# A change to a kernel

A Trainium2 kernel in Tile for eight cores. Each change is traced through the code before it is run; then its result is given, and at the end why.

## The inputs

From the reference program:

~~~python
D_MODEL = 1024
BATCH = 1
SEQ = 1024
DEPTH = 1
N_SB_HEADS = 8
SB_HEAD_DIM = 64
SB_WIDTH = N_SB_HEADS * SB_HEAD_DIM
POOL_WINDOWS = (2, 4, 8, 16)
N_POOL_GROUPS = len(POOL_WINDOWS)
POOL_GROUP_DIM = 128
POOL_WIDTH = N_POOL_GROUPS * POOL_GROUP_DIM
MIX_WIDTH = SB_WIDTH + POOL_WIDTH
IN_PROJ_WIDTH = 3 * SB_WIDTH + POOL_WIDTH
Q_BLOCK = 128
N_EXPERT_GROUPS = 4
EXPERTS_PER_GROUP = 4
N_EXPERTS = N_EXPERT_GROUPS * EXPERTS_PER_GROUP
TOP_K_IN_GROUP = 2
EXPERT_HIDDEN = 512
DEEPNORM_ALPHA = (2.0 * DEPTH) ** 0.25
DEEPNORM_BETA = (8.0 * DEPTH) ** -0.25
LN_EPS = 1e-5
N_MOD = 6
kernel_name = "hybrid_stickbreak_pool_hmoe_deepnorm_adaln"
_drawn_inputs = setup_float32
def setup_float32(seed: int = 0) -> dict:
    key = jax.random.key(0)
    ks = jax.random.split(key, 20)
    f32 = jnp.float32
    n = lambda k, shape, s: jax.random.normal(k, shape, f32) * s
    d = D_MODEL
    w_in = n(ks[4], (DEPTH, d, IN_PROJ_WIDTH), d ** -0.5)
    v_cols = jnp.zeros((IN_PROJ_WIDTH,), f32).at[2 * SB_WIDTH:3 * SB_WIDTH].set(1.0)
    w_in = w_in * (1.0 + (DEEPNORM_BETA - 1.0) * v_cols)
    return {
        "x": n(ks[0], (BATCH, SEQ, d), 1.0),
        "c": n(ks[1], (BATCH, d), 1.0),
        "w_ada": n(ks[2], (DEPTH, d, N_MOD * d), 0.1 * d ** -0.5),
        "b_ada": n(ks[3], (DEPTH, N_MOD * d), 0.01),
        "w_in": w_in,
        "w_pool": n(ks[5], (DEPTH, N_POOL_GROUPS, POOL_GROUP_DIM, POOL_GROUP_DIM), POOL_GROUP_DIM ** -0.5),
        "pool_scale": 1.0 + n(ks[6], (DEPTH, POOL_WIDTH), 0.05),
        "w_out": n(ks[7], (DEPTH, MIX_WIDTH, d), DEEPNORM_BETA * MIX_WIDTH ** -0.5),
        "ln1_g": 1.0 + n(ks[8], (DEPTH, d), 0.02),
        "ln1_b": n(ks[9], (DEPTH, d), 0.02),
        "w_router_group": n(ks[10], (DEPTH, d, N_EXPERT_GROUPS), d ** -0.5),
        "b_router_group": n(ks[11], (DEPTH, N_EXPERT_GROUPS), 0.01),
        "w_router_expert": n(ks[12], (DEPTH, d, N_EXPERTS), d ** -0.5),
        "b_router_expert": n(ks[13], (DEPTH, N_EXPERTS), 0.01),
        "w_gate": n(ks[14], (DEPTH, N_EXPERTS, d, EXPERT_HIDDEN), d ** -0.5),
        "w_up": n(ks[15], (DEPTH, N_EXPERTS, d, EXPERT_HIDDEN), DEEPNORM_BETA * d ** -0.5),
        "w_down": n(ks[16], (DEPTH, N_EXPERTS, EXPERT_HIDDEN, d), DEEPNORM_BETA * EXPERT_HIDDEN ** -0.5),
        "ln2_g": 1.0 + n(ks[17], (DEPTH, d), 0.02),
        "ln2_b": n(ks[18], (DEPTH, d), 0.02),
    }
def setup_float32(seed=0):
    import zlib
    import numpy as np
    out = dict(_drawn_inputs(seed))
    spreads = {}
    factors = {'b_ada': 6.167,
     'pool_scale': 3.402,
     'ln1_g': 24.574,
     'ln1_b': 23.372,
     'b_router_group': 200.0,
     'b_router_expert': 200.0,
     'ln2_g': 23.757,
     'ln2_b': 23.998,
     'w_router_expert': 19.226,
     'w_router_group': 6.523,
     'w_gate': 5.814,
     'w_up': 5.431,
     'w_down': 5.434}
    for name, (base, spread) in spreads.items():
        noise = np.random.default_rng([zlib.crc32(name.encode()), seed]).standard_normal(out[name].shape)
        drawn = base * np.exp(spread * noise) if base else spread * noise
        out[name] = __import__('jax').numpy.asarray(drawn.astype(out[name].dtype))
    for name, factor in factors.items():
        out[name] = (out[name] * factor).astype(out[name].dtype)
    return out
def setup_inputs():
    return {k: jnp.asarray(v).astype(jnp.bfloat16) for k, v in setup_float32(0).items()}
~~~

## The kernel

This version passes the check below.

~~~python
import numpy as np
import concourse.bass as bass
from concourse import mybir
from concourse.libnrt import TRN2_NUM_CORES_PER_NODE, PhysicalAddress, get_dma_mask_from_physical, logical_to_physical_core_id
F32 = mybir.dt.float32
F16 = mybir.dt.float16
BF = mybir.dt.bfloat16
U32 = mybir.dt.uint32
ACT = mybir.ActivationFunctionType
OP = mybir.AluOpType
AX = mybir.AxisListType
ALPHA = 2.0 ** 0.25
EPS = 1e-5
GROUPS = [list(range(8))]
CAP = 40
def _to_rank0(logical, node):
    me = logical_to_physical_core_id(logical, node, trn_type="TRN2")
    dst = logical_to_physical_core_id(logical - logical % 8, node, trn_type="TRN2")
    return me, dst, get_dma_mask_from_physical(me, dst)
def input_shard_spec():
    ax = ("core_a", "core_b", "hbm")
    return {
        "x": (None, ax, None),
        "c": (None, ax),
        "w_ada": (None, ax, None),
    }
def _pool_consts():
    b = np.zeros((4, 128, 3, 128), np.float32)
    for g, w in enumerate((2, 4, 8, 16)):
        for t in range(128):
            for s in range(128):
                if 0 <= t - s < w:
                    b[g, s, 0, t] = 1.0 / w
                    b[g, s, 2, t] = 1.0 / min(t + 1, w)
                if 0 <= t + 128 - s < w:
                    b[g, s, 1, t] = 1.0 / w
            b[g, t, 0, t] -= 1.0
            b[g, t, 2, t] -= 1.0
    return b.astype(np.float16)
def kernel(tc, ins, outs):
    from contextlib import ExitStack
    nc = tc.nc
    V, S, T, G, SY = nc.vector, nc.scalar, nc.tensor, nc.gpsimd, nc.sync
    pid = nc.partition_id()
    idx = np.arange(128)
    poolc = nc.inline_tensor(_pool_consts(), name="poolc")
    tri_np = np.zeros((128, 5, 128), np.float16)
    tri_np[:, 0, :] = -1.0 * (idx[:, None] >= idx[None, :])
    tri_np[:, 1, :] = -1.0
    tri_np[:, 2, :] = np.eye(128)
    tri_np[:, 3, :] = (idx[:, None] <= idx[None, :])
    tri_np[:, 4, :] = -30000.0 * (idx[:, None] >= idx[None, :])
    tric = nc.inline_tensor(tri_np, name="tric")
    eyec = nc.inline_tensor(np.eye(128, dtype=np.float32), name="eyec")
    iotac = nc.inline_tensor(np.tile(np.arange(1, CAP + 1, dtype=np.float16)[None, :], (128, 16)), name="iotac")
    misc_np = np.zeros((128, 16), np.float32)
    misc_np[:, 0:16] = np.arange(16)[None, :]
    miscc = nc.inline_tensor(misc_np, name="miscc")
    with ExitStack() as ctx:
        ep = ctx.enter_context
        cst = ep(tc.tile_pool(name="cst", bufs=1))
        wk = ep(tc.tile_pool(name="wk", bufs=2))
        wka = ep(tc.tile_pool(name="wka", bufs=4))
        big = ep(tc.tile_pool(name="big", bufs=1))
        psA = ep(tc.tile_pool(name="psA", bufs=6, space=bass.MemoryType.PSUM))
        psO = ep(tc.tile_pool(name="psO", bufs=2, space=bass.MemoryType.PSUM))
        def pst(name, shape=(128, 512), dt=F32):
            return psA.tile(list(shape), dt, name=name, tag="a")
        xo = big.tile([128, 1024], BF, name="xo")
        SY.dma_start(out=xo[:], in_=ins["x"][0])
        tri = cst.tile([128, 5, 128], F16, name="tri")
        S.dma_start(out=tri[:], in_=tric[:, :, :])
        cT = cst.tile([128, 1], BF, name="cT")
        S.dma_start(out=cT[:], in_=ins["c"].rearrange("a p -> p a"))
        wada = big.tile([128, 6144], BF, name="wada", tag="sp")
        SY.dma_start(out=wada[:, 0:2048], in_=ins["w_ada"][0, :, 0:2048])
        bad = cst.tile([48, 128], BF, name="bad")
        S.dma_start(out=bad[:], in_=ins["b_ada"].rearrange("a (t p) -> (a t) p", p=128))
        win = big.tile([128, 8, 4, 64], BF, name="win", tag="win")
        wsrc = ins["w_in"][0].rearrange("(k p) (s c) -> p k s c", p=128, c=512)
        for s in range(4):
            SY.dma_start(out=win[:, :, s, :], in_=wsrc[:, :, s, bass.ds(pid * 64, 64)])
        ident16 = tri[:, 2, :]
        idb = cst.tile([128, 128], BF, name="idb")
        G.tensor_copy(idb[:], ident16)
        half = cst.tile([128, 8], F32, name="half")
        G.memset(half[:], -0.5)
        warm = cst.tile([128, 8], F32, name="warm")
        G.memset(warm[:], 1.0)
        G.tensor_tensor(warm[:, 0:1], warm[:, 0:1], half[:, 0:1], OP.pow)
        def stats(srcs, nm, eps):
            s6 = cst.tile([128, len(srcs), 6], F32, name=nm + "s")
            mvx = cst.tile([128, 2], F32, name=nm + "m")
            rr = cst.tile([128, 1], F32, name=nm + "r")
            for h, a in enumerate(srcs):
                V.bn_stats(s6[:, h, :], a)
            V.bn_aggr(mvx[:], s6[:])
            V.tensor_scalar(rr[:], mvx[:, 1:2], eps, None, OP.add)
            G.tensor_tensor(rr[:], rr[:], half[:, 0:1], OP.pow)
            return mvx[:, 0:1], rr[:, 0:1]
        zero = cst.tile([128, 512], F16, name="zero")
        G.memset(zero[:], 0.0)
        hTs = [big.tile([128, 4, CAP, 8], BF, name="hT%d" % x) for x in range(2)]
        mu0, rr0 = stats([xo[:, 0:512], xo[:, 512:1024]], "l0", EPS)
        xn = big.tile([128, 1024], F16, name="xn", tag="xn")
        xT = big.tile([128, 8, 128], F16, name="xT", tag="xT")
        xg = [big.tile([128, 8, 4, 128], F16, name="xg%d" % h, tag="xg%d" % h) for h in range(2)]
        for h in range(2):
            V.tensor_scalar(xn[:, h * 512:(h + 1) * 512], xo[:, h * 512:(h + 1) * 512], mu0, rr0, OP.subtract, OP.mult)
            pt = pst("pt", (128, 4, 128), F16)
            for i in range(4):
                k = h * 4 + i
                T.transpose(pt[:, i, :], xn[:, k * 128:(k + 1) * 128], ident16)
            (S.copy if h else V.tensor_copy)(xT[:, h * 4:(h + 1) * 4], pt[:])
        def keep_warm(n, lhsT, rhs):
            pwm = pst("pwm")
            for i in range(n):
                T.matmul(pwm[:], lhsT, rhs, start=True, stop=True)
        cs = cst.tile([128, 1], F16, name="cs")
        S.activation(cs[:], cT[:], ACT.Silu)
        pbd = pst("pbd", (128, 48), BF)
        T.transpose(pbd[:], bad[:], idb[0:48, 0:48])
        bsc = cst.tile([128, 48], F32, name="bsc")
        V.tensor_scalar(bsc[:], pbd[:], 0.125, None, OP.mult)
        mym = cst.tile([128, 48], F32, name="mym")
        modA = cst.tile([128, 8, 16], F32, name="modA")
        modB = cst.tile([128, 8, 32], F32, name="modB")
        mp = cst.tile([128, 48], F32, name="mp")
        def matvec(t0, t1):
            pm = pst("pm")
            for t in range(t0, t1):
                T.matmul(pm[:, t:t + 1], wada[:, t * 128:(t + 1) * 128], cs[:, 0:1], start=True, stop=True)
            V.tensor_tensor(mym[:, t0:t1], pm[:, t0:t1], bsc[:, t0:t1], OP.add)
        wbot = big.tile([128, 4, 1024], BF, name="wbot")
        wtop = big.tile([128, 4, 1024], BF, name="wtop", tag="wt")
        wpl = cst.tile([64, 8, 128], BF, name="wpl")
        psc = cst.tile([128, 4], BF, name="psc")
        psc32 = cst.tile([128, 4], F32, name="psc32")
        lnr = big.tile([128, 4, 1024], BF, name="lnr")
        bm = cst.tile([128, 3, 128], F16, name="bm")
        wr = cst.tile([128, 8, 20], BF, name="wr")
        br = cst.tile([128, 20], BF, name="br")
        iot = cst.tile([128, 16, CAP], F16, name="iot")
        msc = cst.tile([128, 16], F32, name="msc")
        eye32 = cst.tile([128, 128], F32, name="eye32")
        with tc.collective(replica_groups=GROUPS, shared_outs=[xg[0][:], xg[1][:], modA[:]], sems=3) as cc:
            rA, r0, r1 = cc.sems
            matvec(0, 16)
            keep_warm(9, ident16, tri[:, 0:4, :])
            iA = cc.remote_dma_broadcast_einops(modA[:], mym[:, 0:16], remote_sem=rA, repeat="R p f -> S p R f")
            i0 = cc.remote_dma_broadcast_einops(xg[0][:].rearrange("p r k t -> p r (k t)"), xT[:, 0:4].rearrange("p k t -> p (k t)"), remote_sem=r0, repeat="R p f -> S p R f")
            i1 = cc.remote_dma_broadcast_einops(xg[1][:].rearrange("p r k t -> p r (k t)"), xT[:, 4:8].rearrange("p k t -> p (k t)"), remote_sem=r1, repeat="R p f -> S p R f")
            cc.wait_inc(rA, iA, acquire=[modA[:]])
            for t in (wada[0:1, 2048:2049], wbot[0:1, 0, 0:1], wtop[:, 0, 0:1], lnr[:, :, 0:1], wpl[0:1, 0, 0:1], bm[0:1, 0, 0:1], psc[0:1, 0:1], wr[0:1, 0, 0:5], br[0:1, 0:5], iot[0:1, 0, 0:1], msc[0:1, 0:1], eye32[0:1, 0:1]):
                src = modA[0:t.shape[0], 0, 0:1]
                if t.shape[-1] == 5:
                    src = modA[0:1, 0, 0:5]
                if len(t.shape) == 3:
                    src = modA[:, 0, 0:4].unsqueeze(2)
                V.tensor_copy(t, src)
            SY.dma_start(out=wada[:, 2048:], in_=ins["w_ada"][0, :, 2048:])
            SY.dma_start(out=bm[:], in_=poolc[bass.ds(pid // 2, 1), :, :, :].rearrange("o p a b -> p (o a) b"))
            SY.dma_start(out=wpl[:], in_=ins["w_pool"][0].rearrange("g (h c) e -> c (g h) e", c=64))
            SY.dma_start(out=psc[:], in_=ins["pool_scale"].rearrange("a (g e) -> e (a g)", e=128))
            SY.dma_start(out=wbot[:], in_=ins["w_out"][0, 512:1024, :].rearrange("(g p) n -> p g n", p=128))
            for r in range(8):
                SY.dma_start(out=wtop[16 * r:16 * r + 16], in_=ins["w_out"][0, 64 * r:64 * r + 64, :].rearrange("(h q) n -> q h n", q=16))
            V.tensor_reduce(mp[:, 0:16], modA[:].rearrange("p r t -> p t r"), AX.X, OP.add)
            cc.wait_inc(r0, i0, acquire=[xg[0][:]])
            cc.wait_inc(r1, i1, acquire=[xg[1][:]])
        V.tensor_scalar(mp[:, 8:16], mp[:, 8:16], 1.0, None, OP.add)
        sh16 = cst.tile([128, 8], F16, name="sh16")
        V.tensor_copy(sh16[:], mp[:, 0:8])
        sc1 = mp[:, 8:16]
        ws = big.tile([128, 8, 256], F16, name="ws", tag="ws")
        for k in range(8):
            if k % 3 < 2:
                V.tensor_scalar(ws[:, k], win[:, k].rearrange("p s c -> p (s c)"), sc1[:, k:k + 1], None, OP.mult)
            else:
                S.activation(ws[:, k], win[:, k].rearrange("p s c -> p (s c)"), ACT.Copy, scale=sc1[:, k:k + 1])
        pb = pst("pb")
        for j in range(2):
            for k in range(8):
                T.matmul(pb[:, j:j + 1], win[:, k, 2 * j:2 * j + 2, :].rearrange("p s c -> p (s c)"), sh16[:, k:k + 1], start=(k == 0), stop=(k == 7))
        bqk = cst.tile([128, 2], F32, name="bqk")
        V.tensor_copy(bqk[:], pb[:, 0:2])
        S.activation(warm[:, 1:2], warm[:, 0:1], ACT.Softplus)
        qT = big.tile([128, 1024], F16, name="qT")
        G.memset(qT[64:128], 0.0)
        kT = big.tile([128, 1024], F16, name="kT")
        G.memset(kT[64:128], 0.0)
        pq = [pst("pq%d" % h) for h in range(2)]
        for kh in range(2):
            for h in range(2):
                for i in range(4):
                    k = kh * 4 + i
                    T.matmul(pq[h][:], ws[:, k, 0:128], xg[kh][:, 4 * h:4 * h + 4, i, :], start=(k == 0), stop=(k == 7))
        for h in range(2):
            V.tensor_scalar(qT[0:64, h * 512:(h + 1) * 512], pq[h][0:64], bqk[0:64, 0:1], 0.125, OP.add, OP.mult)
            S.activation(kT[0:64, h * 512:(h + 1) * 512], pq[h][64:128], ACT.Identity, bias=bqk[64:128, 0:1])
        vp = big.tile([128, 8, 128], F16, name="vp")
        vpT = big.tile([128, 1024], F16, name="vpT")
        def proj_vp(h):
            pv = pst("pv")
            for k in range(8):
                T.matmul(pv[:], ws[:, k, 128:256], xg[k // 4][:, 4 * h:4 * h + 4, k % 4, :], start=(k == 0), stop=(k == 7))
            V.tensor_scalar(vpT[:, h * 512:(h + 1) * 512], pv[:], bqk[:, 1:2], None, OP.add)
        def turn_vp(h):
            pt = pst("ptv", (128, 4, 128), F16)
            for i in range(4):
                T.transpose(pt[:, i, :], vpT[:, h * 512 + i * 128:h * 512 + (i + 1) * 128], ident16)
            V.tensor_copy(vp[:, h * 4:(h + 1) * 4, :], pt[:])
        spt = big.tile([128, 4608], F16, name="spt", tag="sp")
        sst = big.tile([128, 3584], F16, name="sst", tag="ss")
        offs, n0 = {}, 0
        for h in range(2):
            for kb in range(4 * h + 4):
                offs[kb, h] = n0 - max(kb * 128, h * 512)
                n0 += (h + 1) * 512 - max(kb * 128, h * 512)
        offs2, n0 = {}, 0
        for h in range(2):
            for kb in range(4 * h + 3):
                a = max((kb + 1) * 128, h * 512)
                offs2[kb, h] = n0 - a
                n0 += (h + 1) * 512 - a
        def sp(kb, h, a, e):
            o = offs[kb, h]
            return spt[:, o + a:o + e]
        def ss(kb, h, a, e):
            o = offs2[kb, h]
            return sst[:, o + a:o + e]
        def rng(kb, h):
            lo = kb * 128
            return lo, max(lo, h * 512), (h + 1) * 512
        def logits(pz, kb, h, last):
            lo, a, e = rng(kb, h)
            o = h * 512
            dg = lo >= h * 512
            T.matmul(pz[:, a - o:], kT[:, lo:lo + 128], qT[:, a:e], start=True, stop=(last and not dg))
            if dg:
                T.matmul(pz[:, a - o:a - o + 128], ident16, tri[:, 4, :], start=False, stop=last)
        def soft(h, kbs):
            for kb in kbs:
                lo, a, e = rng(kb, h)
                pz = pst("pz")
                logits(pz, kb, h, True)
                S.activation(sp(kb, h, a, e), pz[:, a - h * 512:], ACT.Softplus)
                if kb > 0:
                    if lo >= h * 512:
                        V.tensor_copy(ss(kb - 1, h, a, a + 128), sp(kb, h, a, a + 128))
                        if a + 128 < e:
                            V.tensor_tensor(ss(kb - 1, h, a + 128, e), ss(kb, h, a + 128, e), sp(kb, h, a + 128, e), OP.add)
                    else:
                        V.tensor_tensor(ss(kb - 1, h, a, e), ss(kb, h, a, e), sp(kb, h, a, e), OP.add)
        po = [psO.tile([128, 512], F32, name="po%d" % h, tag="o") for h in range(2)]
        def weights(h, kb):
            o = h * 512
            lo, a, e = rng(kb, h)
            pz = pst("pz2")
            logits(pz, kb, h, False)
            a2 = a + 128 if lo >= o else a
            T.matmul(pz[:, a - o:], tri[:, 0, :], sp(kb, h, a, e), start=False, stop=(a2 >= e))
            if a2 < e:
                T.matmul(pz[:, a2 - o:], tri[:, 1, :], ss(kb, h, a2, e), start=False, stop=True)
            at = wka.tile([128, 512], F16, name="at")
            S.activation(at[:, a - o:], pz[:, a - o:], ACT.Exp)
            return h, kb, at
        def values(h, kb, at):
            o = h * 512
            lo, a, e = rng(kb, h)
            T.matmul(po[h][:, a - o:], vp[:, kb, :], at[:, a - o:], start=(kb == 0), stop=(kb == 4 * h + 3))
        snd = big.tile([64, 8, 128], F16, name="snd", tag="xT")
        sndp = big.tile([64, 8, 128], F16, name="sndp")
        def pool(h):
            pp = pst("pp")
            for i in range(4):
                b = h * 4 + i
                o = pp[0:64, i * 128:(i + 1) * 128]
                if b == 0:
                    T.matmul(o, vp[:, 0, 64:128], bm[:, 2, :], start=True, stop=True)
                else:
                    T.matmul(o, vp[:, b, 64:128], bm[:, 0, :], start=True, stop=False)
                    T.matmul(o, vp[:, b - 1, 64:128], bm[:, 1, :], start=False, stop=True)
            V.tensor_copy(sndp[:, h * 4:(h + 1) * 4].rearrange("p s t -> p (s t)"), pp[0:64])
        wg = big.tile([128, 2, 8, 512], BF, name="wg", tag="wg")
        wu = big.tile([128, 2, 8, 512], BF, name="wu")
        wd = big.tile([128, 2, 4, 1024], BF, name="wd")
        SY.dma_start(out=wr[:, :, 0:4], in_=ins["w_router_group"][0].rearrange("(k p) n -> p k n", p=128))
        SY.dma_start(out=wr[:, :, 4:20], in_=ins["w_router_expert"][0].rearrange("(k p) n -> p k n", p=128))
        SY.dma_start(out=br[:, 0:4], in_=ins["b_router_group"][0:1, :].to_broadcast([128, 4]))
        SY.dma_start(out=br[:, 4:20], in_=ins["b_router_expert"][0:1, :].to_broadcast([128, 16]))
        SY.dma_start(out=iot[:].rearrange("p a b -> p (a b)"), in_=iotac[:, :])
        SY.dma_start(out=msc[:], in_=miscc[:, :])
        SY.dma_start(out=eye32[:], in_=eyec[:, :])
        for t in (wg[0:1, 0, 0, 0:1], wu[0:1, 0, 0, 0:1], wd[0:1, 0, 0, 0:1]):
            V.tensor_copy(t, modA[0:1, 0, 0:1])
        for j, n in enumerate(("ln1_g", "ln1_b", "ln2_g", "ln2_b")):
            SY.dma_start(out=lnr[:, j, :], in_=ins[n][0:1, :].to_broadcast([128, 1024]))
        def load_expert(x):
            SY.dma_start(out=wg[:, x], in_=ins["w_gate"][0, bass.ds(pid + 8 * x, 1)].rearrange("o (k p) n -> p (o k) n", p=128))
            SY.dma_start(out=wu[:, x], in_=ins["w_up"][0, bass.ds(pid + 8 * x, 1)].rearrange("o (k p) n -> p (o k) n", p=128))
            SY.dma_start(out=wd[:, x], in_=ins["w_down"][0, bass.ds(pid + 8 * x, 1)].rearrange("o (k p) n -> p (o k) n", p=128))
        load_expert(0)
        G.tensor_copy(psc32[:], psc[:])
        soft(0, (3, 2, 1, 0))
        proj_vp(0)
        with tc.collective(replica_groups=GROUPS, shared_outs=[modB[:]], sems=1) as cc:
            (rB,) = cc.sems
            matvec(16, 48)
            iB = cc.remote_dma_broadcast_einops(modB[:], mym[:, 16:48], remote_sem=rB, repeat="R p f -> S p R f")
            cc.wait_inc(rB, iB, acquire=[modB[:]])
        soft(1, (7, 6, 5, 4))
        turn_vp(0)
        proj_vp(1)
        soft(1, (3, 2))
        turn_vp(1)
        soft(1, (1, 0))
        for n in (4, 2):
            G.tensor_tensor(modB[:, 0:n], modB[:, 0:n], modB[:, n:2 * n], OP.add)
        G.tensor_tensor(mp[:, 16:48], modB[:, 0], modB[:, 1], OP.add)
        G.tensor_scalar(mp[:, 16:24], mp[:, 16:24], 1.0, None, OP.add)
        G.tensor_scalar(mp[:, 32:48], mp[:, 32:48], 1.0, None, OP.add)
        gt1, sh2, sc2, gt2 = [mp[:, 8 * s:8 * s + 8] for s in (2, 3, 4, 5)]
        grow = big.tile([128, 2, 1024], F16, name="grow")
        g16 = cst.tile([128, 16], F16, name="g16")
        G.tensor_scalar(g16[:, 0:8], gt1, 1.0 / ALPHA, None, OP.mult)
        G.tensor_scalar(g16[:, 8:16], gt2, 1.0 / ALPHA, None, OP.mult)
        def build_grow(j):
            for h in range(2):
                pg = pst("pg")
                for i in range(4):
                    k = j * 8 + h * 4 + i
                    T.matmul(pg[:, i * 128:(i + 1) * 128], g16[:, k:k + 1].to_broadcast([128, 128]), ident16, start=True, stop=True)
                V.tensor_copy(grow[:, j, h * 512:(h + 1) * 512], pg[:])
        wbg = big.tile([128, 4, 1024], F16, name="wbg", tag="wbg")
        wtg = big.tile([128, 4, 1024], F16, name="wtg")
        wr32 = cst.tile([128, 8, 20], F32, name="wr32")
        wrm = cst.tile([128, 8, 24], F32, name="wrm")
        brr = cst.tile([128, 24], F32, name="brr")
        csum = cst.tile([128, 24], F32, name="csum")
        hl = cst.tile([128, 2, 16], F16, name="hl")
        G.memset(wrm[:], 0.0)
        G.memset(brr[:], -3.0e38)
        G.memset(csum[:], 0.0)
        def build_router():
            V.tensor_copy(wr32[:], wr[:])
            V.tensor_tensor(wrm[:, :, 0:4], wr32[:, :, 0:4], sc2.unsqueeze(2).to_broadcast([128, 8, 4]), OP.mult)
            V.tensor_tensor(wrm[:, :, 8:24], wr32[:, :, 4:20], sc2.unsqueeze(2).to_broadcast([128, 8, 16]), OP.mult)
            G.tensor_copy(hl[0:1, 0, 0:1], rcv[0:1, 0, 0:1])
            G.tensor_copy(hl[:, 0], mp[:, 24:40])
            G.tensor_tensor(hl[:, 1], mp[:, 24:40], hl[:, 0], OP.subtract)
            pbr = pst("pbr", (128, 64))
            for j in range(2):
                for u in range(2):
                    for k in range(8):
                        T.matmul(pbr[:, 32 * j:32 * j + 20], hl[:, u, 8 * j + k:8 * j + k + 1].to_broadcast([128, 128]), wr[:, k, :], start=(u == 0 and k == 0), stop=(u == 1 and k == 7))
            V.tensor_tensor(brr[:, 0:4], pbr[:, 0:4], br[:, 0:4], OP.add)
            V.tensor_tensor(brr[:, 8:24], pbr[:, 4:20], br[:, 4:20], OP.add)
            V.tensor_copy(csum[:, 0:4], pbr[:, 32:36])
            V.tensor_copy(csum[:, 8:24], pbr[:, 36:52])
        todo = [(h, kb) for h in range(2) for kb in range(4 * h + 4)]
        queue = []
        for n, (h, kb) in enumerate(todo):
            queue.append(weights(h, kb))
            if n == 1:
                pool(0)
                pool(1)
            if n == 3:
                rcvp = big.tile([64, 8, 128], F16, name="rcvp")
                with tc.collective(replica_groups=GROUPS, shared_outs=[rcvp[:]], sems=1) as cc:
                    (recv,) = cc.sems
                    inc = cc.remote_dma_broadcast_einops(rcvp[:], sndp[:], remote_sem=recv, rearrange="R p S f -> S p R f")
                    cc.wait_inc(recv, inc, acquire=[rcvp[:]])
            if n == 4:
                build_grow(0)
                V.tensor_tensor(wbg[:], wbot[:], grow[:, 0:1, :].to_broadcast([128, 4, 1024]), OP.mult)
                V.tensor_tensor(wtg[:], wtop[:], grow[:, 0:1, :].to_broadcast([128, 4, 1024]), OP.mult)
            if len(queue) > 2:
                values(*queue.pop(0))
        while queue:
            values(*queue.pop(0))
        S.copy(snd[:, 0:4].rearrange("p s t -> p (s t)"), po[0][0:64])
        V.tensor_copy(snd[:, 4:6].rearrange("p s t -> p (s t)"), po[1][0:64, 0:256])
        S.copy(snd[:, 6:8].rearrange("p s t -> p (s t)"), po[1][0:64, 256:512])
        rcv = big.tile([128, 4, 128], F16, name="rcv")
        with tc.collective(replica_groups=GROUPS, shared_outs=[rcv[:]], sems=1) as cc:
            (recv,) = cc.sems
            inc = cc.remote_dma_broadcast_einops(rcv[:], snd[:], remote_sem=recv, rearrange="R (h q) S f -> S (R q) h f", sizes={"q": 16})
            cc.wait_inc(recv, inc, acquire=[rcv[:]])
        for t in (wg[0:1, 1, 0, 0:1], wu[0:1, 1, 0, 0:1], wd[0:1, 1, 0, 0:1]):
            G.tensor_copy(t, rcv[0:1, 0, 0:1])
        load_expert(1)
        pmt = pst("pmt", (128, 4, 128))
        mT = big.tile([128, 4, 128], F16, name="mT")
        for g in range(4):
            for u in range(2):
                T.matmul(pmt[:, g, :], wpl[:, 2 * g + u, :], rcvp[:, 2 * g + u, :], start=(u == 0), stop=(u == 1))
        for g in range(4):
            S.activation(mT[:, g, :], pmt[:, g, :], ACT.Copy, scale=psc32[:, g:g + 1])
        pmix = [pst("pmix") for h in range(2)]
        for h in range(2):
            sl = slice(h * 512, (h + 1) * 512)
            T.matmul(pmix[h][:], idb[:], xo[:, sl], start=True, stop=False)
            for g in range(4):
                T.matmul(pmix[h][:], mT[:, g, :], wbg[:, g, sl], start=False, stop=False)
        for h in range(2):
            sl = slice(h * 512, (h + 1) * 512)
            for r in range(4):
                T.matmul(pmix[h][:], rcv[:, r, :], wtg[:, r, sl], start=False, stop=(r == 3))
        build_router()
        mu, rr = stats([pmix[0][:], pmix[1][:]], "l1", EPS / ALPHA ** 2)
        x1 = big.tile([128, 1024], F32, name="x1", tag="win")
        for h in range(2):
            sl = slice(h * 512, (h + 1) * 512)
            V.scalar_tensor_tensor(x1[:, sl], pmix[h][:], mu, lnr[:, 0, sl], OP.subtract, OP.mult)
            V.scalar_tensor_tensor(x1[:, sl], x1[:, sl], rr, lnr[:, 1, sl], OP.mult, OP.add)
        xnT = big.tile([128, 8, 128], F32, name="xnT", tag="ws")
        pl = psO.tile([128, 512], F32, name="pl", tag="o")
        for h in range(2):
            sl = slice(h * 512, (h + 1) * 512)
            pt = pst("ptr", (128, 4, 128))
            for i in range(4):
                k = h * 4 + i
                T.transpose(pt[:, i, :], x1[:, k * 128:(k + 1) * 128], eye32[:])
            S.copy(xnT[:, h * 4:(h + 1) * 4], pt[:])
            for i in range(4):
                k = h * 4 + i
                T.matmul(pl[:, 0:24], xnT[:, k, :], wrm[:, k, :], start=(k == 0), stop=(k == 7))
        mu2, rr2 = stats([x1[:, 0:512], x1[:, 512:1024]], "l2", EPS)
        xn16 = big.tile([128, 1024], F16, name="xn16", tag="xn")
        nmr = cst.tile([128, 1], F32, name="nmr")
        V.scalar_tensor_tensor(nmr[:], mu2, -1.0, rr2, OP.mult, OP.mult)
        for h in range(2):
            sl = slice(h * 512, (h + 1) * 512)
            S.activation(xn16[:, sl], x1[:, sl], ACT.Identity, bias=nmr[:], scale=rr2)
        lgt = cst.tile([128, 24], F32, name="lgt")
        lg = cst.tile([128, 24], F32, name="lg")
        V.scalar_tensor_tensor(lgt[:], csum[:], nmr[:, 0:1], brr[:], OP.mult, OP.add)
        V.scalar_tensor_tensor(lg[:], pl[:, 0:24], rr2, lgt[:], OP.mult, OP.add)
        gm = cst.tile([128, 4], F32, name="gm")
        gs = cst.tile([128, 8], F32, name="gs")
        g8 = lg[:, 0:8]
        gv = cst.tile([128, 8], F32, name="gv")
        gi = cst.tile([128, 8], U32, name="gi")
        V.max(gv[:], g8)
        V.max_index(gi[:], gv[:], g8)
        V.tensor_scalar(gs[:, 1:2], gv[:, 0:1], -1.0, None, OP.mult)
        S.activation(gm[:], lg[:, 0:4], ACT.Exp, bias=gs[:, 1:2], accum_out=gs[:, 2:3])
        gif = cst.tile([128, 8], F32, name="gif")
        V.tensor_copy(gif[:], gi[:])
        pen = cst.tile([128, 4], F32, name="pen")
        V.tensor_scalar(pen[:], msc[:, 0:4], gif[:, 0:1], -3.0e38, OP.not_equal, OP.mult)
        em = cst.tile([128, 16], F32, name="em")
        V.tensor_tensor(em[:].rearrange("p (g j) -> p g j", g=4), lg[:, 8:24].rearrange("p (g j) -> p g j", g=4), pen[:].unsqueeze(2).to_broadcast([128, 4, 4]), OP.add)
        ev = cst.tile([128, 8], F32, name="ev")
        ei = cst.tile([128, 8], U32, name="ei")
        V.max(ev[:], em[:])
        V.max_index(ei[:], ev[:], em[:])
        eif = cst.tile([128, 8], F32, name="eif")
        V.tensor_copy(eif[:], ei[:])
        c1 = cst.tile([128, 16], F32, name="c1")
        c2 = cst.tile([128, 16], F32, name="c2")
        sel = cst.tile([128, 16], F16, name="sel")
        V.tensor_scalar(c1[:], msc[:, 0:16], eif[:, 0:1], None, OP.is_equal)
        V.tensor_scalar(c2[:], msc[:, 0:16], eif[:, 1:2], None, OP.is_equal)
        V.tensor_tensor(sel[:], c1[:], c2[:], OP.add)
        prk = pst("prk", (128, 32))
        T.matmul(prk[:, 0:16], tri[:, 3, :], sel[:], start=True, stop=True)
        T.matmul(prk[:, 16:32], tri[:, 1, :], sel[:], start=True, stop=True)
        rk = cst.tile([128, 16], F16, name="rk")
        V.tensor_tensor(rk[:], prk[:, 0:16], sel[:], OP.mult)
        oh = big.tile([128, 16, CAP], F16, name="oh")
        for x in range(2):
            V.tensor_tensor(oh[:, 8 * x:8 * x + 8], iot[:, 0:8], rk[:, 8 * x:8 * x + 8].unsqueeze(2).to_broadcast([128, 8, CAP]), OP.is_equal)
        eyex = cst.tile([128, 128], F32, name="eyex")
        G.tensor_copy(eyex[:, 0:1], lg[:, 0:1])
        G.tensor_copy(eyex[:], eye32[:])
        pc = [psO.tile([128, 512], F32, name="pc%d" % h, tag="o") for h in range(2)]
        for h in range(2):
            T.matmul(pc[h][:], eyex[:], x1[:, h * 512:(h + 1) * 512], start=True, stop=False)
        eSt = big.tile([128, 2, 8, 8, CAP], BF, name="eS", tag="wt")
        eS = [eSt[:, x] for x in range(2)]
        eR = [big.tile([128, 8, 8, CAP], BF, name="eR%d" % x, tag="xg%d" % x) for x in range(2)]
        NS = 8 * CAP
        GR = ((0, 16, 0), (16, 16, 0), (24, 8, 64))
        yr = big.tile([128, 2, 3, 1024], BF, name="yr", tag="sp")
        cnt = cst.tile([1, 16], F32, name="cnt")
        cga = cst.tile([1, 8, 16], F32, name="cga")
        V.tensor_scalar(cnt[:], prk[0:1, 16:32], -1.0, None, OP.mult)
        with tc.collective(replica_groups=GROUPS, shared_outs=[cga[:], eR[0][:], eR[1][:]], sems=3) as cc:
            incs = []
            inc = cc.remote_dma_broadcast_einops(cga[:], cnt[:], remote_sem=cc.sems[2], repeat="R p f -> S p R f")
            cc.wait_inc(cc.sems[2], inc, acquire=[cga[:]])
            for x in range(2):
                for k in range(8):
                    pe = pst("pe", (128, 8, CAP))
                    T.matmul(pe[:], xn16[:, k * 128:(k + 1) * 128], oh[:, 8 * x:8 * x + 8, :], start=True, stop=True)
                    if k % 2:
                        V.tensor_scalar(eSt[:, x, :, k, :], pe[:], sc2[:, k:k + 1], sh2[:, k:k + 1], OP.mult, OP.add)
                    else:
                        S.activation(eSt[:, x, :, k, :], pe[:], ACT.Identity, bias=sh2[:, k:k + 1], scale=sc2[:, k:k + 1])
                incs.append(cc.remote_dma_broadcast_einops(eR[x][:].rearrange("p r k j -> p r (k j)"), eSt[:, x].rearrange("p r k j -> p r (k j)"), remote_sem=cc.sems[x], rearrange="R p S f -> S p R f"))
            for x in range(2):
                cc.wait_inc(cc.sems[x], incs[x], acquire=[eR[x][:]])
        wm = cst.tile([1, 16], F32, name="wm")
        wf = cst.tile([1, 4], F32, name="wf")
        wi = cst.tile([1, 4], U32, name="wi")
        V.tensor_reduce(wm[:], cga[:].rearrange("p r e -> p e r"), AX.X, OP.max)
        V.tensor_scalar(wf[:, 0:2], wm[:].rearrange("p (x s) -> p x s", x=2)[:, :, bass.ds(pid, 1)].rearrange("p x o -> p (x o)"), 1.0, float(CAP), OP.max, OP.min)
        V.tensor_scalar(wf[:, 2:4], wf[:, 0:2], 32.5, 510.0, OP.is_gt, OP.mult)
        V.tensor_scalar(wf[:, 2:4], wf[:, 2:4], 2.0, None, OP.add)
        V.tensor_copy(wi[:], wf[:])
        shp = {}
        for x in range(2):
            why = "clamped on the vector engine"
            w = nc.values_load(wi[0:1, x:x + 1], engines=[mybir.EngineType.PE], min_val=1, max_val=CAP, skip_runtime_bounds_check_because=why)
            w3 = nc.values_load(wi[0:1, 2 + x:3 + x], engines=[mybir.EngineType.PE], min_val=2, max_val=512, skip_runtime_bounds_check_because=why)
            shp[x] = [T.shape_register(3 * x + i) for i in range(3)]
            T.move_shape(shp[x], [[(1, w), (CAP, 8)], [(1, w), (8 * CAP, 8)], [(1, w3)]])
        d2 = cst.tile([128, 4], F32, name="d2")
        V.tensor_tensor(d2[:, 0:1], ev[:, 1:2], ev[:, 0:1], OP.subtract)
        S.activation(d2[:, 1:2], d2[:, 0:1], ACT.Exp)
        V.tensor_scalar(d2[:, 2:3], d2[:, 1:2], 1.0, gs[:, 2:3], OP.add, OP.mult)
        w12 = cst.tile([128, 2], F32, name="w12")
        V.reciprocal(w12[:, 0:1], d2[:, 2:3])
        V.tensor_tensor(w12[:, 1:2], w12[:, 0:1], d2[:, 1:2], OP.mult)
        wsel = cst.tile([128, 16], F16, name="wsel")
        V.tensor_scalar(c1[:], c1[:], w12[:, 0:1], None, OP.mult)
        V.scalar_tensor_tensor(wsel[:], c2[:], w12[:, 1:2], c1[:], OP.mult, OP.add)
        ohw = big.tile([128, 2, CAP, 8], F16, name="ohw")
        for x in range(2):
            G.tensor_tensor(ohw[:, x].rearrange("p j s -> p s j"), oh[:, 8 * x:8 * x + 8], wsel[:, 8 * x:8 * x + 8].unsqueeze(2).to_broadcast([128, 8, CAP]), OP.mult)
        build_grow(1)
        WT = big.tile([128, 2, 3, 128], F16, name="WT")
        with tc.collective(replica_groups=GROUPS, shared_outs=[yr[:]], sems=6) as cc:
            incs = []
            for x in range(2):
                hT = hTs[x]
                rt = shp[x]
                for m in range(4):
                    pgt = pst("pgt", (128, 8, CAP))
                    pup = pst("pup", (128, 8, CAP))
                    S.copy(pgt[:].rearrange("p r j -> p (r j)"), zero[:, 0:NS])
                    V.memset(pup[:], 0.0)
                    for k in range(8):
                        T.matmul(pgt[:].shape_from_register(rt[0]), wg[:, x, k, m * 128:(m + 1) * 128], eR[x][:, :, k, :].shape_from_register(rt[1]), start=(k == 0), stop=(k == 7))
                    for k in range(8):
                        T.matmul(pup[:].shape_from_register(rt[0]), wu[:, x, k, m * 128:(m + 1) * 128], eR[x][:, :, k, :].shape_from_register(rt[1]), start=(k == 0), stop=(k == 7))
                    sg = wk.tile([128, 8, CAP], F32, name="sg")
                    S.activation(sg[:], pgt[:], ACT.Silu)
                    V.tensor_tensor(hT[:, m].rearrange("p j r -> p r j"), sg[:], pup[:], OP.mult)
                for g, (j0, q, p0) in enumerate(GR):
                    rows = slice(p0, 128)
                    ye = wk.tile([128, 1024], BF, name="ye%d" % g)
                    for h in range(2):
                        py = pst("py")
                        fp = (lambda a: a.shape_from_register(rt[2])) if g == 2 else (lambda a: a)
                        if g == 2:
                            S.copy(py[:], zero[:])
                        for m in range(4):
                            T.matmul(fp(py[:]), hT[:, m, j0:j0 + 16, :].rearrange("p j r -> p (j r)"), fp(wd[:, x, m, h * 512:(h + 1) * 512]), start=(m == 0), stop=(m == 3))
                        V.tensor_tensor(ye[rows, h * 512:(h + 1) * 512], py[rows], grow[rows, 1, h * 512:(h + 1) * 512], OP.mult)
                    incs.append(cc.remote_dma_broadcast_einops(yr[rows, x, g, :], ye[rows, :], remote_sem=cc.sems[x * 3 + g], rearrange="R (q S) f -> S (q R) f", sizes={"q": q}))
                    pw = pst("pwt", (128, 128), F16)
                    T.transpose(pw[:], ohw[:, x, j0:j0 + 16, :].rearrange("p j s -> p (j s)"), ident16)
                    S.copy(WT[rows, x, g, :], pw[rows])
            for i in range(6):
                cc.wait_inc(cc.sems[i], incs[i], acquire=[yr[GR[i % 3][2]:, i // 3, i % 3, :]])
        for x in range(2):
            for g in range(3):
                rows = slice(GR[g][2], 128)
                for h in range(2):
                    sl = slice(h * 512, (h + 1) * 512)
                    T.matmul(pc[h][:], WT[rows, x, g, :], yr[rows, x, g, sl], start=False, stop=(x == 1 and g == 2))
        mu3, rr3 = stats([pc[0][:], pc[1][:]], "l3", EPS / ALPHA ** 2)
        nm3 = cst.tile([128, 1], F32, name="nm3")
        V.scalar_tensor_tensor(nm3[:], mu3, -1.0, rr3, OP.mult, OP.mult)
        ob = big.tile([128, 2, 512], BF, name="ob")
        t2 = big.tile([128, 2, 512], F16, name="t2", tag="ss")
        for h in range(2):
            sl = slice(h * 512, (h + 1) * 512)
            S.activation(t2[:, h], pc[h][:], ACT.Identity, bias=nm3[:], scale=rr3)
            V.tensor_tensor(t2[:, h], t2[:, h], lnr[:, 2, sl], OP.mult)
            V.tensor_tensor(ob[:, h], t2[:, h], lnr[:, 3, sl], OP.add)
        oa = big.tile([128, 2, 8, 512], BF, name="oa", tag="wg")
        node = TRN2_NUM_CORES_PER_NODE
        same = all(_to_rank0(k, 0) == _to_rank0(k, 1) for k in range(node))
        with tc.collective(replica_groups=GROUPS, shared_outs=[oa[:]], sems=2) as cc:
            for arm in tc.SwitchCoreId([mybir.EngineType.Pool, mybir.EngineType.SP], n=node if same else 4 * node):
                r = arm.logical % 8
                first = arm.logical - r
                me, dst, mask = _to_rank0(arm.logical, arm.node_id_4)
                pa = PhysicalAddress.from_phys(dst)
                for h in range(2):
                    cc.remote_dma(oa[:, h, r, :], ob[:, h, :], remote_sem=cc.sems[h], pid=pa.pnc, routing_id=pa.rid, dma_engine_mask=mask)
                if r == 0:
                    total = sum(bin(_to_rank0(first + k, arm.node_id_4)[2]).count("1") for k in range(8))
                    for h in range(2):
                        cc.wait_inc(cc.sems[h], total, acquire=[oa[:, h]])
                        SY.dma_start(out=outs[0][0, :, h * 512:(h + 1) * 512].rearrange("(r p) f -> p r f", p=128), in_=oa[:, h])
~~~

## The check

Each version is built for the chip and then run in the instruction-level simulator with its race detector on. The run must end, and the outputs must be finite and agree with the reference within bounds. A version can fail by a data race, a semaphore race, a deadlock, NaN or inf, wrong values, a read of memory that it has not written, or a refusal by the build. The simulator fills memory that was never written with NaN and refuses most reads of bytes that still belong to an earlier tile. Tile gives a tile its slot at its first write; tiles of one tag take their slots in the order in which the code first writes them, while other ready work may be reordered; a deadlock over slots is found when the kernel is built.

## Change 1, to the kernel above

~~~diff
--- before.py
+++ after.py
@@ -239,11 +239,14 @@
             T.matmul(pz[:, a - o:], kT[:, lo:lo + 128], qT[:, a:e], start=True, stop=(last and not dg))
             if dg:
                 T.matmul(pz[:, a - o:a - o + 128], ident16, tri[:, 4, :], start=False, stop=last)
+        look = cst.tile([1, 1], F32, name="look")
         def soft(h, kbs):
             for kb in kbs:
                 lo, a, e = rng(kb, h)
                 pz = pst("pz")
                 logits(pz, kb, h, True)
+                if h == 0:
+                    V.tensor_copy(look[:], pz[0:1, 511:512])
                 S.activation(sp(kb, h, a, e), pz[:, a - h * 512:], ACT.Softplus)
                 if kb > 0:
                     if lo >= h * 512:
@@ -292,15 +295,13 @@
         SY.dma_start(out=iot[:].rearrange("p a b -> p (a b)"), in_=iotac[:, :])
         SY.dma_start(out=msc[:], in_=miscc[:, :])
         SY.dma_start(out=eye32[:], in_=eyec[:, :])
-        for t in (wg[0:1, 0, 0, 0:1], wu[0:1, 0, 0, 0:1], wd[0:1, 0, 0, 0:1]):
-            V.tensor_copy(t, modA[0:1, 0, 0:1])
         for j, n in enumerate(("ln1_g", "ln1_b", "ln2_g", "ln2_b")):
             SY.dma_start(out=lnr[:, j, :], in_=ins[n][0:1, :].to_broadcast([128, 1024]))
-        def load_expert(x):
-            SY.dma_start(out=wg[:, x], in_=ins["w_gate"][0, bass.ds(pid + 8 * x, 1)].rearrange("o (k p) n -> p (o k) n", p=128))
-            SY.dma_start(out=wu[:, x], in_=ins["w_up"][0, bass.ds(pid + 8 * x, 1)].rearrange("o (k p) n -> p (o k) n", p=128))
-            SY.dma_start(out=wd[:, x], in_=ins["w_down"][0, bass.ds(pid + 8 * x, 1)].rearrange("o (k p) n -> p (o k) n", p=128))
-        load_expert(0)
+        loads = [(w, n, x) for x in range(2) for w, n in ((wg, "w_gate"), (wu, "w_up"), (wd, "w_down"))]
+        def load_expert(lo, hi, after):
+            for w, n, x in loads[lo:hi]:
+                G.tensor_copy(w[0:1, x, 0, 0:1], after)
+                SY.dma_start(out=w[:, x], in_=ins[n][0, bass.ds(pid + 8 * x, 1)].rearrange("o (k p) n -> p (o k) n", p=128))
         G.tensor_copy(psc32[:], psc[:])
         soft(0, (3, 2, 1, 0))
         proj_vp(0)
@@ -339,6 +340,8 @@
         brr = cst.tile([128, 24], F32, name="brr")
         csum = cst.tile([128, 24], F32, name="csum")
         hl = cst.tile([128, 2, 16], F16, name="hl")
+        pbs = cst.tile([128, 40], F32, name="pbs")
+        wrh = cst.tile([128, 2, 8, 24], F16, name="wrh")
         G.memset(wrm[:], 0.0)
         G.memset(brr[:], -3.0e38)
         G.memset(csum[:], 0.0)
@@ -346,6 +349,8 @@
             V.tensor_copy(wr32[:], wr[:])
             V.tensor_tensor(wrm[:, :, 0:4], wr32[:, :, 0:4], sc2.unsqueeze(2).to_broadcast([128, 8, 4]), OP.mult)
             V.tensor_tensor(wrm[:, :, 8:24], wr32[:, :, 4:20], sc2.unsqueeze(2).to_broadcast([128, 8, 16]), OP.mult)
+            V.tensor_copy(wrh[:, 0], wrm[:])
+            V.tensor_tensor(wrh[:, 1], wrm[:], wrh[:, 0], OP.subtract)
             G.tensor_copy(hl[0:1, 0, 0:1], rcv[0:1, 0, 0:1])
             G.tensor_copy(hl[:, 0], mp[:, 24:40])
             G.tensor_tensor(hl[:, 1], mp[:, 24:40], hl[:, 0], OP.subtract)
@@ -353,11 +358,12 @@
             for j in range(2):
                 for u in range(2):
                     for k in range(8):
-                        T.matmul(pbr[:, 32 * j:32 * j + 20], hl[:, u, 8 * j + k:8 * j + k + 1].to_broadcast([128, 128]), wr[:, k, :], start=(u == 0 and k == 0), stop=(u == 1 and k == 7))
-            V.tensor_tensor(brr[:, 0:4], pbr[:, 0:4], br[:, 0:4], OP.add)
-            V.tensor_tensor(brr[:, 8:24], pbr[:, 4:20], br[:, 4:20], OP.add)
-            V.tensor_copy(csum[:, 0:4], pbr[:, 32:36])
-            V.tensor_copy(csum[:, 8:24], pbr[:, 36:52])
+                        T.matmul(pbr[:, 20 * j:20 * j + 20], hl[:, u, 8 * j + k:8 * j + k + 1].to_broadcast([128, 128]), wr[:, k, :], start=(u == 0 and k == 0), stop=(u == 1 and k == 7))
+            S.copy(pbs[:], pbr[:, 0:40])
+            G.tensor_tensor(brr[:, 0:4], pbs[:, 0:4], br[:, 0:4], OP.add)
+            G.tensor_tensor(brr[:, 8:24], pbs[:, 4:20], br[:, 4:20], OP.add)
+            G.tensor_copy(csum[:, 0:4], pbs[:, 20:24])
+            G.tensor_copy(csum[:, 8:24], pbs[:, 24:40])
         todo = [(h, kb) for h in range(2) for kb in range(4 * h + 4)]
         queue = []
         for n, (h, kb) in enumerate(todo):
@@ -371,6 +377,7 @@
                     (recv,) = cc.sems
                     inc = cc.remote_dma_broadcast_einops(rcvp[:], sndp[:], remote_sem=recv, rearrange="R p S f -> S p R f")
                     cc.wait_inc(recv, inc, acquire=[rcvp[:]])
+                load_expert(0, 2, rcvp[0:1, 0, 0:1])
             if n == 4:
                 build_grow(0)
                 V.tensor_tensor(wbg[:], wbot[:], grow[:, 0:1, :].to_broadcast([128, 4, 1024]), OP.mult)
@@ -387,9 +394,7 @@
             (recv,) = cc.sems
             inc = cc.remote_dma_broadcast_einops(rcv[:], snd[:], remote_sem=recv, rearrange="R (h q) S f -> S (R q) h f", sizes={"q": 16})
             cc.wait_inc(recv, inc, acquire=[rcv[:]])
-        for t in (wg[0:1, 1, 0, 0:1], wu[0:1, 1, 0, 0:1], wd[0:1, 1, 0, 0:1]):
-            G.tensor_copy(t, rcv[0:1, 0, 0:1])
-        load_expert(1)
+        load_expert(2, 6, rcv[0:1, 0, 0:1])
         pmt = pst("pmt", (128, 4, 128))
         mT = big.tile([128, 4, 128], F16, name="mT")
         for g in range(4):
@@ -414,19 +419,26 @@
             sl = slice(h * 512, (h + 1) * 512)
             V.scalar_tensor_tensor(x1[:, sl], pmix[h][:], mu, lnr[:, 0, sl], OP.subtract, OP.mult)
             V.scalar_tensor_tensor(x1[:, sl], x1[:, sl], rr, lnr[:, 1, sl], OP.mult, OP.add)
-        xnT = big.tile([128, 8, 128], F32, name="xnT", tag="ws")
+        xnT = big.tile([128, 2, 8, 128], F16, name="xnT", tag="ws")
         pl = psO.tile([128, 512], F32, name="pl", tag="o")
-        for h in range(2):
-            sl = slice(h * 512, (h + 1) * 512)
+        ptx = []
+        for h in range(2):
             pt = pst("ptr", (128, 4, 128))
+            ptx.append(pt)
             for i in range(4):
                 k = h * 4 + i
                 T.transpose(pt[:, i, :], x1[:, k * 128:(k + 1) * 128], eye32[:])
-            S.copy(xnT[:, h * 4:(h + 1) * 4], pt[:])
+            S.copy(xnT[:, 0, h * 4:(h + 1) * 4], pt[:])
             for i in range(4):
                 k = h * 4 + i
-                T.matmul(pl[:, 0:24], xnT[:, k, :], wrm[:, k, :], start=(k == 0), stop=(k == 7))
+                for u in range(2):
+                    T.matmul(pl[:, 0:24], xnT[:, 0, k, :], wrh[:, u, k, :], start=(k == 0 and u == 0), stop=False)
         mu2, rr2 = stats([x1[:, 0:512], x1[:, 512:1024]], "l2", EPS)
+        for h in range(2):
+            V.tensor_tensor(xnT[:, 1, h * 4:(h + 1) * 4], ptx[h][:], xnT[:, 0, h * 4:(h + 1) * 4], OP.subtract)
+            for i in range(4):
+                k = h * 4 + i
+                T.matmul(pl[:, 0:24], xnT[:, 1, k, :], wrh[:, 0, k, :], start=False, stop=(k == 7))
         xn16 = big.tile([128, 1024], F16, name="xn16", tag="xn")
         nmr = cst.tile([128, 1], F32, name="nmr")
         V.scalar_tensor_tensor(nmr[:], mu2, -1.0, rr2, OP.mult, OP.mult)
@@ -472,12 +484,6 @@
         oh = big.tile([128, 16, CAP], F16, name="oh")
         for x in range(2):
             V.tensor_tensor(oh[:, 8 * x:8 * x + 8], iot[:, 0:8], rk[:, 8 * x:8 * x + 8].unsqueeze(2).to_broadcast([128, 8, CAP]), OP.is_equal)
-        eyex = cst.tile([128, 128], F32, name="eyex")
-        G.tensor_copy(eyex[:, 0:1], lg[:, 0:1])
-        G.tensor_copy(eyex[:], eye32[:])
-        pc = [psO.tile([128, 512], F32, name="pc%d" % h, tag="o") for h in range(2)]
-        for h in range(2):
-            T.matmul(pc[h][:], eyex[:], x1[:, h * 512:(h + 1) * 512], start=True, stop=False)
         eSt = big.tile([128, 2, 8, 8, CAP], BF, name="eS", tag="wt")
         eS = [eSt[:, x] for x in range(2)]
         eR = [big.tile([128, 8, 8, CAP], BF, name="eR%d" % x, tag="xg%d" % x) for x in range(2)]
@@ -491,32 +497,44 @@
             incs = []
             inc = cc.remote_dma_broadcast_einops(cga[:], cnt[:], remote_sem=cc.sems[2], repeat="R p f -> S p R f")
             cc.wait_inc(cc.sems[2], inc, acquire=[cga[:]])
+            with tc.manual_schedule(engines={mybir.EngineType.DVE}):
+                for x in range(2):
+                    if x == 1:
+                        wm = cst.tile([1, 16], F32, name="wm")
+                        wf = cst.tile([1, 4], F32, name="wf")
+                        wi = cst.tile([1, 4], U32, name="wi")
+                        V.tensor_reduce(wm[:], cga[:].rearrange("p r e -> p e r"), AX.X, OP.max)
+                        V.tensor_scalar(wf[:, 0:2], wm[:].rearrange("p (x s) -> p x s", x=2)[:, :, bass.ds(pid, 1)].rearrange("p x o -> p (x o)"), 1.0, float(CAP), OP.max, OP.min)
+                        V.tensor_scalar(wf[:, 2:4], wf[:, 0:2], 32.5, 510.0, OP.is_gt, OP.mult)
+                        V.tensor_scalar(wf[:, 2:4], wf[:, 2:4], 2.0, None, OP.add)
+                        V.tensor_copy(wi[:], wf[:])
+                    for k in range(8):
+                        pe = pst("pe", (128, 8, CAP))
+                        T.matmul(pe[:], xn16[:, k * 128:(k + 1) * 128], oh[:, 8 * x:8 * x + 8, :], start=True, stop=True)
+                        if k % 2:
+                            V.tensor_scalar(eSt[:, x, :, k, :], pe[:], sc2[:, k:k + 1], sh2[:, k:k + 1], OP.mult, OP.add)
+                        else:
+                            S.activation(eSt[:, x, :, k, :], pe[:], ACT.Identity, bias=sh2[:, k:k + 1], scale=sc2[:, k:k + 1])
+                    incs.append(cc.remote_dma_broadcast_einops(eR[x][:].rearrange("p r k j -> p r (k j)"), eSt[:, x].rearrange("p r k j -> p r (k j)"), remote_sem=cc.sems[x], rearrange="R p S f -> S p R f"))
+            shp = {}
             for x in range(2):
-                for k in range(8):
-                    pe = pst("pe", (128, 8, CAP))
-                    T.matmul(pe[:], xn16[:, k * 128:(k + 1) * 128], oh[:, 8 * x:8 * x + 8, :], start=True, stop=True)
-                    if k % 2:
-                        V.tensor_scalar(eSt[:, x, :, k, :], pe[:], sc2[:, k:k + 1], sh2[:, k:k + 1], OP.mult, OP.add)
-                    else:
-                        S.activation(eSt[:, x, :, k, :], pe[:], ACT.Identity, bias=sh2[:, k:k + 1], scale=sc2[:, k:k + 1])
-                incs.append(cc.remote_dma_broadcast_einops(eR[x][:].rearrange("p r k j -> p r (k j)"), eSt[:, x].rearrange("p r k j -> p r (k j)"), remote_sem=cc.sems[x], rearrange="R p S f -> S p R f"))
+                why = "clamped on the vector engine"
+                w = nc.values_load(wi[0:1, x:x + 1], engines=[mybir.EngineType.PE], min_val=1, max_val=CAP, skip_runtime_bounds_check_because=why)
+                w3 = nc.values_load(wi[0:1, 2 + x:3 + x], engines=[mybir.EngineType.PE], min_val=2, max_val=512, skip_runtime_bounds_check_because=why)
+                shp[x] = [T.shape_register(3 * x + i) for i in range(3)]
+                T.move_shape(shp[x], [[(1, w), (CAP, 8)], [(1, w), (8 * CAP, 8)], [(1, w3)]])
             for x in range(2):
                 cc.wait_inc(cc.sems[x], incs[x], acquire=[eR[x][:]])
-        wm = cst.tile([1, 16], F32, name="wm")
-        wf = cst.tile([1, 4], F32, name="wf")
-        wi = cst.tile([1, 4], U32, name="wi")
-        V.tensor_reduce(wm[:], cga[:].rearrange("p r e -> p e r"), AX.X, OP.max)
-        V.tensor_scalar(wf[:, 0:2], wm[:].rearrange("p (x s) -> p x s", x=2)[:, :, bass.ds(pid, 1)].rearrange("p x o -> p (x o)"), 1.0, float(CAP), OP.max, OP.min)
-        V.tensor_scalar(wf[:, 2:4], wf[:, 0:2], 32.5, 510.0, OP.is_gt, OP.mult)
-        V.tensor_scalar(wf[:, 2:4], wf[:, 2:4], 2.0, None, OP.add)
-        V.tensor_copy(wi[:], wf[:])
-        shp = {}
-        for x in range(2):
-            why = "clamped on the vector engine"
-            w = nc.values_load(wi[0:1, x:x + 1], engines=[mybir.EngineType.PE], min_val=1, max_val=CAP, skip_runtime_bounds_check_because=why)
-            w3 = nc.values_load(wi[0:1, 2 + x:3 + x], engines=[mybir.EngineType.PE], min_val=2, max_val=512, skip_runtime_bounds_check_because=why)
-            shp[x] = [T.shape_register(3 * x + i) for i in range(3)]
-            T.move_shape(shp[x], [[(1, w), (CAP, 8)], [(1, w), (8 * CAP, 8)], [(1, w3)]])
+        xhl = big.tile([128, 2, 1024], F16, name="xhl", tag="wbg")
+        G.tensor_copy(xhl[:, 0], x1[:])
+        G.tensor_tensor(xhl[:, 1], x1[:], xhl[:, 0], OP.subtract)
+        eyex = cst.tile([128, 128], F16, name="eyex")
+        V.tensor_copy(eyex[:, 0:1], eSt[:, 1, 0, 7, 0:1])
+        V.tensor_copy(eyex[:], ident16)
+        pc = [psO.tile([128, 512], F32, name="pc%d" % h, tag="o") for h in range(2)]
+        for h in range(2):
+            for u in range(2):
+                T.matmul(pc[h][:], eyex[:], xhl[:, u, h * 512:(h + 1) * 512], start=(u == 0), stop=False)
         d2 = cst.tile([128, 4], F32, name="d2")
         V.tensor_tensor(d2[:, 0:1], ev[:, 1:2], ev[:, 0:1], OP.subtract)
         S.activation(d2[:, 1:2], d2[:, 0:1], ACT.Exp)
~~~

### Trace

1. Hunks in order.
   - `soft` gains `look` [1,1] F32, a V copy out of `pz` for h == 0.
   - The V touches of `wg`/`wu`/`wd` go, and `load_expert(lo, hi, after)` walks six `loads`.
   - `pbs` [128,40] F32 and `wrh` [128,2,8,24] F16 are added, and `pbr` is packed 20 columns apart.
   - `load_expert(0, 2, ...)` sits at n == 3 and `load_expert(2, 6, ...)` after `rcv`.
   - `xnT` becomes two F16 halves (tag "ws"), and `pl` gets three products.
   - `eyex`/`pc` move later, in F16, with `xhl` under tag "wbg".
   - The `pe` loop and the `wm`/`wf`/`wi` chain go inside `tc.manual_schedule` for DVE, and `values_load` moves before the eR waits.

2. `V.tensor_copy(look[:], pz[0:1, 511:512])`. For h = 0, o = 0 and e = 512. Trip kb = 3 has a = 384, so `pz[:, 384:]` is written; kb = 0 has a = 0. Column 511 is written in every trip. The V read and the S Softplus read share a bank, which the Trainium skill's PSUM page calls a collision even between two reads; Tile serializes two engines on one bank of one tensor. `look` is never read.

3. Does the extra reader of `pz` close a slot cycle? `spt` shares "sp" with `wada` (bufs=1), so the first Softplus waits for `matvec(16, 48)`, written later. Tag "a" first writes run pz (kb 3, 2, 1, 0), pv, pm: 4 + 1 + 1 = 6 slots, against bufs=6. The `pq` tiles are free by then through the qT and kT writes. So `pm` gets the sixth slot with all four `pz` still held. The `look` copies need only the logits matmul and take no PSUM slot. `wada` is then released and the Softplus runs. The count is exact and unchanged.

4. Expert loads. `loads` is wg0, wu0, wd0, wg1, wu1, wd1. `[0:2]` and `[2:6]` cover all six once. `rcvp` is acquired in the same n == 3 branch before the first call, and `rcv` before the second. Each `G.tensor_copy(w[0:1, x, 0, 0:1], after)` writes an element that the SY load then overwrites, a tracked write-after-write. Index shapes hold: wd[:, x] is [128,4,1024], and w_down gives k = 4. Under tag "wg" the order remains wg, then `oa`. Later SY work is only the final output, so a load waiting on SY holds nothing that the load itself needs.

5. Router bias. j = 0 fills pbr columns 0–19 and j = 1 fills 20–39. The second `start` clears the bank's bits but not its data, and group 0 has finished all 16 matmuls by then. `S.copy(pbs[:], pbr[:, 0:40])` reads only written columns. Groups are 0:4 and 20:24, experts 4:20 and 24:40, matching `brr` and `csum` slices of widths 4 and 16. GpSimd reads `pbs`, not PSUM, so the rule that GpSimd cannot touch PSUM is kept. The memsets of `brr` and `csum` are on G too and tracked.

6. `wrh`: `V.tensor_copy(wrh[:, 0], wrm[:])`, then the remainder. Columns 4:8 come from the `wrm` memset, so all 24 are written. Weights have a spread near 0.6 for experts and smaller for groups; the remainder near 3e-4 fits fp16.

7. `xnT`: 2·8·128·2 = 4096 bytes, as before and as `ws`. Per h, four fp32 transposes go into a `ptr`, and S writes the high half. The subtraction reads one PSUM input (`ptx[h]`) and one SBUF input, which is legal for VectorE. Both `ptr` tiles stay live until then; with no tag "a" tile first written between the second `ptr` and its last read, six slots suffice.

8. `pl` group: the start is only at k = 0, u = 0. The first loop runs k = 0..7 with two products each, 16 matmuls with `stop=False`; the second adds 8, and the last (k = 7) stops. That is 24 in one bank, with no second start there. The dropped product is low times low, about 2^-22 relative. Does that flip a top-2 choice? Logits near 20 move by roughly 1e-5 or less; a flip needs a near tie of that size, small but not excluded from the printed lines.

9. Manual DVE order: x = 0 V evacuations k = 1, 3, 5, 7; then reduce, clamp and `wi`; then x = 1. The reduce needs `cga`, whose send and `wait_inc` stand ahead of the block. Each core sends `cnt` (from `prk`, ahead of the block) before it waits, and no core's `cnt` depends on another's expert rows. So no cross-core cycle. While DVE waits, x = 1's `pe` tiles of odd k can hold up to four slots, and they drain when DVE resumes. `wm`, `wf`, `wi` are created once, at x == 1, before their readers. `pid` in a V slice is the same expression as before.

10. `values_load` on PE now stands before the eR waits. It reads `wi`, whose writers precede it in the code. `wi` needs x = 0 evacuations and hence earlier `pe` matmuls, so PE placed in dependence order cannot wait on itself. The registers are used later in the `pgt`/`pup`/`py` matmuls.

11. `xhl`: 4096 bytes under "wbg" (8192). The old tile's last readers are the `pmix` matmuls, long before through `x1`. G writes both halves in full. `x1` is about 24.6 times a normalized value, inside fp16 range, and high plus low keeps about 22 bits. `eyex` column 0 is taken from `eSt[:, 1, 0, 7, 0:1]`, written by V at k = 7, x = 1; the remote DMA also only reads it. `ident16` then overwrites all of `eyex`.

12. `pc`: per h, u = 0 starts, u = 1 adds, and the six WT matmuls follow, the last with stop. Tag "o" order: po0, po1, pl, pc0, pc1. pc0 takes a `po` slot and pc1 waits for `lg` to read `pl`, which is computed without `pc`. No cycle.

13. Space per partition. big: 172032. wk: 2·(1280 + 3·2048) = 14848. wka: 4096. cst with 32-byte rounding: about 15264, including 768 for `wrh`, 160 for `pbs`, 256 for `eyex` and 32 for `look`. The total is about 206240 against about 208 KiB. It fits by about 6.6 KB.

14. Weighing. The riskiest new access is the `cga` reduction pinned in the middle of DVE's order; `cc.wait_inc(cc.sems[2], inc, acquire=[cga[:]])` ahead of the block closes it. The tightest count, six PSUM slots in step 3, is unchanged. What remains is a remote chance of a routing flip from the split product, or a builder limit on the manual block that no printed line shows. The forecast is a pass.

Verdict before the run: it passes the check (chance of passing: 84 in 100).

### Result

The version passed the check.

## Why change 1 passed

A near version read memory that it had not written, or went out of bounds:

~~~text
concourse.bass_interp.WorkerFailure: Worker process crashed during simulation: 1 (exit code 1), 2 (exit code 1), 3 (exit code 1), 4 (exit code 1), 5 (exit code 1), 6 (exit code 1), 7 (exit code 1), 8 (exit code 1)
Worker 1 raised RuntimeError: Attempt to read data for psum tensor pbr_682 (id: 47) accessed memory that's potentially conflicting with
- pg_555 (line 68, id: 35)
(The other workers' errors are in this exception's `raised`, and on stderr.)
~~~

From that version to this one:

~~~diff
--- before.py
+++ after.py
@@ -341,5 +341,5 @@
         csum = cst.tile([128, 24], F32, name="csum")
         hl = cst.tile([128, 2, 16], F16, name="hl")
-        pbs = cst.tile([128, 52], F32, name="pbs")
+        pbs = cst.tile([128, 40], F32, name="pbs")
         wrh = cst.tile([128, 2, 8, 24], F16, name="wrh")
         G.memset(wrm[:], 0.0)
@@ -359,10 +359,10 @@
                 for u in range(2):
                     for k in range(8):
-                        T.matmul(pbr[:, 32 * j:32 * j + 20], hl[:, u, 8 * j + k:8 * j + k + 1].to_broadcast([128, 128]), wr[:, k, :], start=(u == 0 and k == 0), stop=(u == 1 and k == 7))
-            S.copy(pbs[:], pbr[:, 0:52])
+                        T.matmul(pbr[:, 20 * j:20 * j + 20], hl[:, u, 8 * j + k:8 * j + k + 1].to_broadcast([128, 128]), wr[:, k, :], start=(u == 0 and k == 0), stop=(u == 1 and k == 7))
+            S.copy(pbs[:], pbr[:, 0:40])
             G.tensor_tensor(brr[:, 0:4], pbs[:, 0:4], br[:, 0:4], OP.add)
             G.tensor_tensor(brr[:, 8:24], pbs[:, 4:20], br[:, 4:20], OP.add)
-            G.tensor_copy(csum[:, 0:4], pbs[:, 32:36])
-            G.tensor_copy(csum[:, 8:24], pbs[:, 36:52])
+            G.tensor_copy(csum[:, 0:4], pbs[:, 20:24])
+            G.tensor_copy(csum[:, 8:24], pbs[:, 24:40])
         todo = [(h, kb) for h in range(2) for kb in range(4 * h + 4)]
         queue = []
~~~

The change replaces four narrow VectorE reads of `pbr` by one wide ScalarE read, so every column inside that read must have been written. It holds because the groups are now adjacent: `pbr[:, 20 * j:20 * j + 20]` writes columns 0–19 and 20–39, and `S.copy(pbs[:], pbr[:, 0:40])` reads exactly those 40. The GpSimd reads of `pbs` at 0:4, 4:20, 20:24 and 24:40 follow the same layout.

The near version kept `32 * j`, so its matmuls wrote 0–19 and 32–51 while `S.copy(pbs[:], pbr[:, 0:52])` also read 20–31. `pbr` takes a slot of tag "a" that earlier held another tile, and those 12 columns still belonged to it. The message names `pbr_682` against `pg_555`, likely a `pg` of `build_grow(0)`.

The rule comes from the check and the message: bytes not rewritten still belong to the earlier tile. In the kernel before change 1 the same gap existed, but its four reads, 0:4, 4:20, 32:36 and 36:52, skipped it. The second `start` at column 20 is harmless: by the Trainium skill's PSUM page it clears the bank's bits, not its data, and group 0 has finished.

On a chip. No chip run of this version is shown, and a pass in the simulator leaves that open.

The trace in hindsight. The forecast was right. Step 5 decided it: it set the written columns 0–19 and 20–39 against the read `pbr[:, 0:40]` and matched the `pbs` slices. The slot count of 4 + 1 + 1 in step 3, the 24 products in step 8 and the 206240 bytes in step 13 recount the same. Step 14 called the `cga` reduction the riskiest access and did not single out the wide copy. The result settles its doubts about a routing flip on these inputs and about the builder accepting the manual block.

To carry over. When several narrow reads of a PSUM tile are merged into one wide copy, list the columns the matmuls write and check that the copy covers no gap between them, even if later code ignores the gap.
